# A change to a kernel

A Trainium2 kernel in raw Bass. Each change is traced through the code before it is run; then its result is given, and at the end why.

## The inputs

From the reference program:

~~~python
D_MODEL = 1024
BATCH = 1
SEQ = 512
DEPTH = 2
GRID_W = 64
Q_BLOCK = 128
HEAD_DIM = 64
EPS = 1e-6
A_HEADS = 8
A_KV_HEADS = 2
A_GROUP = A_HEADS // A_KV_HEADS
A_WIDTH = A_HEADS * HEAD_DIM
A_KV_WIDTH = A_KV_HEADS * HEAD_DIM
ROPE_THETA = 10000.0
B_WIDTH = D_MODEL // 2
B_GROUPS = 8
CONV_WIDTH = 31
EVEN_IN = A_WIDTH + 2 * A_KV_WIDTH + 2 * B_WIDTH
EVEN_MIX = A_WIDTH + B_WIDTH
C_HEADS = 8
C_HEAD_DIM = D_MODEL // (2 * C_HEADS)
C_WIDTH = 2 * C_HEADS * C_HEAD_DIM
ODD_IN = 3 * C_WIDTH
REL_BUCKETS = 32
REL_MAX_DIST = 128
MOE_GROUPS = 4
MOE_PER_GROUP = 8
MOE_EXPERTS = MOE_GROUPS * MOE_PER_GROUP
MOE_TOPK = 2
MOE_HIDDEN = 512
MOE_BLOCK = 128
N_EVEN = (DEPTH + 1) // 2
N_ODD = DEPTH // 2
kernel_name = 'hybrid_gqa_conformer_diffattn_hmoe_encoder'
_drawn_inputs = setup_inputs
def setup_inputs(seed: int = 0) -> dict:
    key = jax.random.key(seed)
    ks = jax.random.split(key, 32)
    f32 = jnp.float32
    def nrm(k, shape, scale):
        return jax.random.normal(k, shape, f32) * scale
    def gain(k, shape):
        return 1.0 + 0.02 * jax.random.normal(k, shape, f32)
    D = D_MODEL
    return {
        'x': jax.random.normal(ks[0], (BATCH, SEQ, D), f32),
        'norm_mix': gain(ks[1], (DEPTH, D)),
        'norm_ffn': gain(ks[2], (DEPTH, D)),
        'norm_final': gain(ks[3], (D,)),
        'ev_w_in': nrm(ks[4], (N_EVEN, D, EVEN_IN), D ** -0.5),
        'ev_q_norm': gain(ks[5], (N_EVEN, HEAD_DIM)),
        'ev_k_norm': gain(ks[6], (N_EVEN, HEAD_DIM)),
        'ev_conv_w': nrm(ks[7], (N_EVEN, CONV_WIDTH, B_WIDTH), CONV_WIDTH ** -0.5),
        'ev_conv_b': nrm(ks[8], (N_EVEN, B_WIDTH), 0.02),
        'ev_gn_g': gain(ks[9], (N_EVEN, B_WIDTH)),
        'ev_gn_b': nrm(ks[10], (N_EVEN, B_WIDTH), 0.02),
        'ev_w_out': nrm(ks[11], (N_EVEN, EVEN_MIX, D), EVEN_MIX ** -0.5),
        'od_w_in': nrm(ks[12], (N_ODD, D, ODD_IN), D ** -0.5),
        'od_lam_q1': nrm(ks[13], (N_ODD, C_HEAD_DIM), 0.1),
        'od_lam_k1': nrm(ks[14], (N_ODD, C_HEAD_DIM), 0.1),
        'od_lam_q2': nrm(ks[15], (N_ODD, C_HEAD_DIM), 0.1),
        'od_lam_k2': nrm(ks[16], (N_ODD, C_HEAD_DIM), 0.1),
        'od_subln': gain(ks[17], (N_ODD, 2 * C_HEAD_DIM)),
        'od_w_out': nrm(ks[18], (N_ODD, C_WIDTH, D), C_WIDTH ** -0.5),
        'rel_bias': nrm(ks[19], (REL_BUCKETS, C_HEADS), 0.5),
        'moe_w_group': nrm(ks[20], (DEPTH, D, MOE_GROUPS), D ** -0.5),
        'moe_b_group': nrm(ks[21], (DEPTH, MOE_GROUPS), 0.01),
        'moe_w_expert': nrm(ks[22], (DEPTH, D, MOE_EXPERTS), D ** -0.5),
        'moe_b_expert': nrm(ks[23], (DEPTH, MOE_EXPERTS), 0.01),
        'moe_w1': nrm(ks[24], (DEPTH, MOE_EXPERTS, D, MOE_HIDDEN), D ** -0.5),
        'moe_w3': nrm(ks[25], (DEPTH, MOE_EXPERTS, D, MOE_HIDDEN), D ** -0.5),
        'moe_w2': nrm(ks[26], (DEPTH, MOE_EXPERTS, MOE_HIDDEN, D), MOE_HIDDEN ** -0.5),
    }
def setup_inputs(seed=0):
    import zlib
    import numpy as np
    out = dict(_drawn_inputs(seed))
    spreads = {}
    factors = {'norm_final': 9.07,
     'ev_q_norm': 5.047,
     'ev_k_norm': 4.614,
     'moe_b_group': 15.189,
     'od_subln': 3.725,
     'moe_b_expert': 2.721}
    for name, (base, spread) in spreads.items():
        noise = np.random.default_rng([zlib.crc32(name.encode()), seed]).standard_normal(out[name].shape)
        drawn = base * np.exp(spread * noise) if base else spread * noise
        out[name] = __import__('jax').numpy.asarray(drawn.astype(out[name].dtype))
    for name, factor in factors.items():
        out[name] = (out[name] * factor).astype(out[name].dtype)
    return out
~~~

## The kernel

This version passes the check below. Parts that the changes do not touch are left out, as marked.

~~~python
import math
P = 128
T, D = 512, 1024
TT, KD = T // P, D // P
DEPTH = 2
HD = 64
A_HEADS, A_KV = 8, 2
A_HEADS_PER_KV = A_HEADS // A_KV
CONV_W = 31
C_HEADS = 8
NG, NPG, NE = 4, 8, 32
FH = 512
FK = FH // P
HH = FH // 2
SLOT = 64
NBLK = NE + 2 * T // SLOT
RING = 3
LAM_INIT = 0.8 - 0.6 * math.exp(-0.3 * 1)
NB_L0, NB_L1 = 6, 8
REL = 1024
RB_W = T + 3 * P
# ... lines 22 to 28 stand in the diff
C_W = _at
P_COLS = {}
_at = 0
for _n, _w in (("nmix", 2 * KD), ("nffn", 2 * KD), ("qn", HD), ("kn", HD), ("convw", 4 * CONV_W), ("convb", 4),
               ("gng", 4), ("gnb", 4), ("subln", 1), ("lam", 4 * HD), ("relb", 8),
# ... lines 34 to 37 left out
def build(nc, x, consts, params, bucket, norm_final, ev_w_in, ev_w_out, od_w_in, od_w_out, w1, w3, w2, out):
# ... lines 39 to 43 left out
    ALU, ACT, AX = mybir.AluOpType, mybir.ActivationFunctionType, mybir.AxisListType.X
    ctx = ExitStack()
    with ctx:
        base = (nc.sbuf_base + 127) // 128 * 128
        size_of = {F32: 4, F32R: 4, BF16: 2, I32: 4, U32: 4}
        class Region:
            def __init__(self, at, size):
                self.at, self.end = at, at + size
            def take(self, name, shape, dt=F32):
                n = size_of[dt]
                for s in shape[1:]:
                    n *= s
                n = (n + 31) // 32 * 32
                t = nc.alloc_sbuf_tensor_at(name, shape, dt, offset=self.at)
                self.at += n
                assert self.at <= self.end, name
                return t
        KB = 1024
# ... lines 62 to 66 left out
        ring_at = rows_at + 16 * KB
        tail_at = ring_at + 144 * KB
        tail_size = nc.sbuf_usable_end - tail_at
        X = keep.take("X", [P, TT, D])
# ... lines 71 to 75 left out
        def cst(name):
            a, w = C_COLS[name]
            return CT[:, a:a + w]
# ... lines 79 to 82 left out
        HN = rows.take("HN", [P, TT, D])
        PT = Region(rows_at, 16 * KB).take("PT", [P, 2, TT, T])
# ... lines 85 to 96 left out
        for s in range(RING):
            W13.append(ring.take(f"w13_{s}", [P, 2, KD, FH]))
            W2.append(ring.take(f"w2_{s}", [P, FK, D]))
        hTf = Region(ring_at + 128 * KB, 16 * KB).take("hTf", [P, KD, T])
        YG = Region(ring_at + 96 * KB, 32 * KB).take("YG", [P, 2 * TT, D])
        gfin = Region(ring_at, 4 * KB).take("gfin", [P, D])
        m0 = Region(ring_at + 32 * KB, 112 * KB)
        hi0, lo0 = m0.take("hi0", [P, KD, T], F32R), m0.take("lo0", [P, KD, T], F32R)
# ... lines 105 to 107 left out
        v0 = m0.take("v0", [P, TT, P])
        sg0 = m0.take("sg0", [P, 4, T])
        hpad = m0.take("hpad", [P, 4, T + CONV_W - 1])
        kvT = sg0[:, 0:2, :]
        ctmp = Region(ring_at + 96 * KB, 8 * KB).take("ctmp", [P, 4, T])
# ... lines 113 to 118 stand in the diff
        hi1, lo1 = m1.take("hi1", [P, KD, T], F32R), m1.take("lo1", [P, KD, T], F32R)
        qT1 = m1.take("qT1", [P, 8, T])
        kT1 = m1.take("kT1", [P, 8, T])
        v1 = m1.take("v1", [P, TT, D])
        kz1 = m1.take("kz1", [P, 2, 2, T])
        Wb = m1.take("Wb", [P, 2, RB_W])
        Pm = m1.take("Pm", [P, 2, 2, T])
        osb = m1.take("osb", [P, 3, T])
        tl = Region(tail_at, tail_size)
        bkt = tl.take("bkt", [32, REL])
# ... lines 129 to 134 stand in the diff
        msum = tl.take("msum", [P, 2, T])
        tl = Region(tail_at, tail_size)
        slotsel = tl.take("slotsel", [P, 8, SLOT])
        blksel = tl.take("blksel", [P, 8, NBLK + 1])
        sm = Region(small_at, 8 * KB)
        mx = sm.take("mx", [P, 64])
        nmx = sm.take("nmx", [P, 64])
        ssum = sm.take("ssum", [P, 64])
        rsum = sm.take("rsum", [P, 64])
# ... lines 144 to 149 stand in the diff
        g8 = sm.take("g8", [P, TT, 8])
        gm = sm.take("gm", [P, TT, 8])
        gi = sm.take("gi", [P, TT, 8], U32)
        em = sm.take("em", [P, TT, 8])
        ei = sm.take("ei", [P, TT, 8], U32)
        r4 = sm.take("r4", [P, 12, TT])
        ohg = sm.take("ohg", [P, TT, NG])
        elw = sm.take("elw", [P, TT, NG, NPG])
        elg = sm.take("elg", [P, TT, NPG])
        eid = sm.take("eid", [P, TT, 2])
        OH = sm.take("OH", [P, TT, 2, NE])
        Mb = sm.take("Mb", [P, TT, NE], BF16)
        sm2 = Region(tail_at + 4 * KB, tail_size - 4 * KB)
        pk = sm2.take("pk", [P, TT, 2, NE])
        keep2 = Region(keep.at, keep.end - keep.at)
# ... lines 165 to 168 left out
        idxI = keep2.take("idxI", [SLOT, NBLK + 1], U32)
        icol = keep2.take("icol", [SLOT, 1], U32)
# ... lines 171 to 174 left out
        nbb = keep2.take("nbb", [NE, P], BF16)
        thrm = keep2.take("thrm", [P, 8, 7])
        B = [ctx.enter_context(nc.psum_tensor(f"bank{i}", [P, 512], F32)) for i in range(8)]
        hn_dram = [nc.dram_tensor(f"hn_dram{l}", (T, D), F32, kind="Internal").ap() for l in range(DEPTH)]
        y_dram = [nc.dram_tensor(f"y_dram{l}", (NBLK * SLOT, D), F32, kind="Internal").ap() for l in range(DEPTH)]
# ... lines 180 to 186 stand in the diff
        s_sq, s_rstd, s_hn, s_htps, s_hi, s_lo = (sem(n) for n in ("s_sq", "s_rstd", "s_hn", "s_htps", "s_hi", "s_lo"))
        s_raw = [sem("s_raw0"), sem("s_raw1")]
# ... lines 189 to 195 stand in the diff
        s_qktr, s_qk = sem("s_qktr"), sem("s_qk")
        s_gmean, s_gcen, s_gsq, s_gvar, s_grs, s_gnr, s_gy = (sem(n) for n in ("s_gmean", "s_gcen", "s_gsq", "s_gvar", "s_grs", "s_gnr", "s_gy"))
        s_s = [sem("s_s0"), sem("s_s1")]
        s_mx = [sem("s_mx0"), sem("s_mx1")]
# ... lines 200 to 208 stand in the diff
        s_ps2, s_kz, s_kzz, s_wb = sem("s_ps2"), sem("s_kz"), sem("s_kzz"), [sem("s_wb0"), sem("s_wb1")]
        s_osb, s_osq, s_ms, s_ors, s_on = (sem(n) for n in ("s_osb", "s_osq", "s_ms", "s_ors", "s_on"))
        s_hfa, s_hfd = sem("s_hfa"), sem("s_hfd")
        s_oln, s_orms = sem("s_oln"), sem("s_orms")
        s_mix = [sem("s_mix0"), sem("s_mix1")]
        def sems2(name):
            return [sem(f"{name}_{l}") for l in range(DEPTH)]
        s_hnst, s_lgps, s_lgT, s_lgtr, s_rt, s_M, s_gexp, s_rank, s_cnt, s_nb, s_bst, s_sel, s_idx, s_tabs = (
            sem(n) for n in ("s_hnst", "s_lgps", "s_lgT", "s_lgtr", "s_rt", "s_M", "s_gexp", "s_rank", "s_cnt", "s_nb", "s_bst",
                             "s_sel", "s_idx", "s_tabs"))
        s_w13 = [[sem(f"s_w13_{l}_{s}") for s in range(RING)] for l in range(DEPTH)]
        s_w2 = [[sem(f"s_w2_{l}_{s}") for s in range(RING)] for l in range(DEPTH)]
# ... lines 221 to 223 left out
        s_yg = [sem(f"s_yg_{j}") for j in range(2 * TT)]
        s_all = sem("s_all")
        s_mo = sems2("s_mo")
        s_out, s_cbf, s_y0 = sem("s_out"), sem("s_cbf"), sem("s_y0")
# ... lines 228 to 246 left out
        def split_hi(act, G, k):
# ... lines 248 to 257 left out
            act.activation(whi[:, u % 4, 0:w], raw[:, c % 2, k % 4, 0:w], ACT.Copy).then_inc(s_uhi, 1)
        def split_lo(dve, G, k):
# ... lines 260 to 263 left out
            dve.tensor_tensor(wlo[:, u % 4, 0:w], raw[:, c % 2, k % 4, 0:w],
                              whi[:, u % 4, 0:w].bitcast(F32), ALU.subtract).then_inc(s_ulo, 1)
        def dense(pe, G, hi, lo, after=None, chunk=None):
# ... lines 267 to 271 left out
            for k in range(KD):
# ... lines 273 to 276 left out
                for a in range(n_banks):
                    b = B[4 * (G % 2) + a][:, :]
                    t = slice(a * P, a * P + P)
                    for n, (wp, xp) in enumerate(((whi, hi), (wlo, hi), (whi, lo))):
# ... lines 281 to 284 left out
                        last = pe.matmul(b, lhsT, rhs, start=(k == 0 and n == 0), stop=(k == KD - 1 and n == 2))
# ... lines 286 to 305 left out
        def _(sp):
            for t in range(TT):
                sp.dma_start(X[:, t, :], x[0, t * P:t * P + P, :]).then_inc(s_x[t], 16)
            sp.dma_start(CT[:, :], consts).then_inc(s_const, 16)
            sp.dma_start(PR[:, :], params).then_inc(s_const, 16)
            load_group(sp, 0)
            sp.dma_start(bkt[:, :], bucket).then_inc(s_bkt, 16)
            load_group(sp, 1)
            sp.wait_ge(s_line, 2)
            sp.dma_start(skew_dram, line[:, :].unsqueeze(1).broadcast_to([8, P, REL])).then_inc(s_line_st, 16)
# ... lines 316 to 324 left out
            for l in range(DEPTH):
# ... lines 326 to 330 left out
                else:
# ... lines 332 to 340 left out
                    for h in range(2, C_HEADS):
                        sp.wait_ge(s_mx[1], 8 * (h - 1))
                        load_bias(sp, h)
                    load_group(sp, NB_L0 + NB_L1 - 1)
                if l == 0:
                    sp.wait_ge(s_cat[0], 8)
                    sp.wait_ge(s_y0, 32)
                else:
                    sp.wait_ge(s_o[1], C_HEADS)
# ... lines 350 to 369 left out
                    load_w2(l, s, e)
                with sp.Fori(1, NE // RING) as i:
                    for s in range(RING):
                        refill(s, sp.snap(i * RING + s))
                for e in range(NE // RING * RING, NE):
# ... lines 375 to 381 stand in the diff
            ident = cst("ident")
            pe.wait_ge(s_const, 32)
            def transposes(i, after=None):
                for k in range(KD):
                    for t in range(TT):
                        if k == 0:
                            pe.wait_ge(s_hn, TT * i + t + 1)
                        last = pe.transpose(B[k][:, t * P:t * P + P], HN[:, t, k * P:k * P + P], ident)
                    last.then_inc(s_htps, 1)
                    if after and k in after:
                        after[k]()
            def mixer0():
                transposes(0)
                pe.wait_ge(s_lo, KD)
                pe.wait_ge(s_bkt, 16)
# ... lines 397 to 399 left out
                def kv_transposes():
                    pe.wait_ge(s_line, 2)
                    for j in range(2):
                        pe.wait_ge(s_kvT, j + 1)
                        for t in range(TT):
                            last = pe.transpose(B[6 + j][:, t * P:t * P + P], kvT[:, j, t * P:t * P + P], ident)
                        last.then_inc(s_kvtr, 1)
                for G in range(4):
                    dense(pe, G, hi0, lo0, {3: kv_transposes} if G == 2 else None)
# ... lines 409 to 411 left out
                for j in range(5):
                    for t in range(TT):
                        last = pe.transpose(B[j][:, t * P:t * P + P], zqk[:, t, j * P:j * P + P], ident)
                    last.then_inc(s_qktr, 1)
                pe.wait_ge(s_qk, 8)
                N = A_HEADS * TT
                for n in range(N + 4):
                    if n < N:
                        h, qt = n // TT, n % TT
                        if n >= 2:
                            pe.wait_ge(s_exp[0], n - 1)
                        pe.matmul(B[n % 2][:, :], qT0[:, h // 2, qt * P:qt * P + P], kz0[:, h // A_HEADS_PER_KV, h % 2, :],
# ... lines 424 to 430 stand in the diff
                            last = pe.transpose(B[2 + m % 2][:, kt * P:kt * P + P], P0[:, m % 3, kt * P:kt * P + P], ident)
# ... lines 432 to 446 stand in the diff
                    else:
                        pe.wait_ge(s_convp, c - DVE_CHUNKS + 1)
                    if c >= 1:
                        pe.wait_ge(s_gcen, c)
                    pe.matmul(B[6][:, :], cst("blk64"), sg0[:, c, :], start=True, stop=True).then_inc(s_gmean, 1)
                def group_variance(c):
# ... lines 453 to 458 stand in the diff
                group_mean(0)
                dense(pe, 4, hi0, lo0, {c: (lambda c=c: group_variance(c)) for c in range(4)}, s_cat[0])
                dense(pe, 5, hi0, lo0)
            def mixer1():
                transposes(2)
# ... lines 464 to 468 left out
                def head_output(h, kts):
                    for kt in kts:
# ... lines 471 to 474 left out
                        last = pe.matmul(B[6][:, :], v1[:, kt, h * P:h * P + P], PT[:, h % 2, kt, :],
                                         start=kt == 0, stop=kt == TT - 1)
                    if kt == TT - 1:
                        last.then_inc(s_o[1], 1)
                def mean_squares(h):
# ... lines 480 to 482 left out
                    pe.matmul(B[7][:, :], cst("mean128"), osq[:, :], start=True, stop=True).then_inc(s_ms, 1)
                N = C_HEADS * TT
                for n in range(N + 4):
                    if n < N:
                        h, qt = n // TT, n % TT
                        if qt == 0:
                            pe.wait_ge(s_kz, 2 * (h + 1))
                        for m in range(2):
                            if n >= 2:
                                pe.wait_ge(s_mx[1], 2 * (n - 2) + m + 1)
                            pe.matmul(B[2 * m + n % 2][:, :], qT1[:, h, qt * P:qt * P + P], kz1[:, h % 2, m, :],
# ... lines 494 to 500 stand in the diff
                            last = pe.transpose(B[4 + m % 2][:, kt * P:kt * P + P], Am[:, m % 2, kt * P:kt * P + P], ident)
                        last.then_inc(s_tr[1], 1)
                    if n >= 7:
                        h, kt = (n - 7) // TT, (n - 7) % TT
# ... lines 505 to 508 left out
                dense(pe, 12, hi1, lo1, {1: lambda: mean_squares(C_HEADS - 1)}, s_cat[1])
                dense(pe, 13, hi1, lo1)
            def router(l):
# ... lines 512 to 519 left out
                for t in range(TT):
                    last = pe.transpose(B[1][:, t * 64:t * 64 + NG + NE], logT[:, t * P:t * P + P], ident[0:NG + NE, 0:NG + NE])
                last.then_inc(s_lgtr, 1)
                pe.wait_ge(s_M, l + 1)
                pe.wait_ge(s_cbf, 3)
                for t in range(TT):
                    for u in range(t + 1):
                        last = pe.matmul(B[2][:, t * NE:t * NE + NE], cbf[:, 0 if u == t else 1, :], Mb[:, u, :],
                                         start=u == 0, stop=u == t)
                last.then_inc(s_rank, 1)
                for t in range(TT):
                    last = pe.matmul(B[3][0:NE, 0:1], Mb[:, t, :], cbf[:, 1, 0:1], start=t == 0, stop=t == TT - 1)
                last.then_inc(s_cnt, 1)
# ... lines 533 to 535 left out
                for j in range(8):
                    last = pe.matmul(B[5][0:SLOT, 0:NBLK + 1], slotsel[:, j, :], blksel[:, j, :], start=j == 0, stop=j == 7)
                last.then_inc(s_idx, 1)
            def experts(l):
                pe.wait_ge(s_tabs, l + 1)
                def row_transposes():
                    pe.transpose(B[0][:, 0:P], xg2[:, 0:P], ident)
                    for k in range(1, KD):
                        last = pe.transpose(B[0][:, k * SLOT:k * SLOT + SLOT], xg[:, k * P:k * P + P], ident[0:SLOT, 0:SLOT])
# ... lines 545 to 549 left out
                def expert(e, s, use):
# ... lines 551 to 553 left out
                    with pe.Fori(b0, b1) as b:
                        pe.wait_ge(s_w13[l][s], 32 * use)
                        pe.wait_ge(s_xT[l], b + 2)
                        for c in range(2):
                            for k in range(KD):
                                for j in range(2):
                                    last = pe.matmul(B[(1, 4)[c]][j * SLOT:j * SLOT + SLOT, 0:HH], xT[:, k, :],
                                                     W13[s][:, j, k, c * HH:c * HH + HH], start=k == 0, stop=k == KD - 1)
                            last.then_inc(s_g1[l], 1)
                        for c in range(2):
# ... lines 564 to 571 left out
                            for k in range(2 * c, 2 * c + 2):
                                for j in range(2):
                                    last = pe.matmul(B[3][j * SLOT:j * SLOT + SLOT, :], hT[:, k, :], W2[s][:, k, j * 512:j * 512 + 512],
# ... lines 575 to 589 left out
        def _(act):
            def rms(i, ready):
# ... lines 592 to 596 left out
                if i == 0:
                    act.wait_ge(s_const, 32)
                act.wait_ge(s_sq, (TT + 1) * i + TT)
                act.activation(stats[:, 4:8], stats[:, 0:4], ACT.Ln, scale=1.0 / D, bias=cst("eps6")).then_inc(s_sq, 1)
# ... lines 601 to 618 left out
            def mixer0():
# ... lines 620 to 622 left out
                for j in range(2):
                    act.wait_ge(s_line_mm, j + 1)
                    act.activation(line[:, j * 512:j * 512 + 512], B[6 + j][0:8, :], ACT.Copy).then_inc(s_line, 1)
# ... lines 626 to 628 left out
                def kv():
                    for a in range(2):
                        act.wait_ge(s_gdone, 4 + 2 * a + 2)
                        act.activation(kvT[:, a, :], B[4 + a][:, :], ACT.Copy).then_inc(s_kvT, 1)
# ... lines 633 to 636 left out
                def head_rstd():
                    act.wait_ge(s_zss, 1)
                    act.activation(ssq[:, :], ssq[:, :], ACT.Ln, scale=1.0 / HD, bias=cst("eps6")).then_inc(s_zsq, 1)
# ... lines 640 to 642 left out
                for j in range(4):
                    act.wait_ge(s_qktr, j + 1)
                    act.activation(qT0[:, j, :], B[j][:, :], ACT.Copy).then_inc(s_qk, 1)
                act.wait_ge(s_qktr, 5)
                act.wait_ge(s_gfree[1], 8)
                def product(i):
                    w, c = pool_taps[i]
                    if i >= 6:
                        act.wait_ge(s_cadd, i - 5)
                    if w == 0:
                        ins = act.activation(sg0[:, c, :], hpad[:, c, 0:T], ACT.Identity, scale=conv_w[:, c, 0:1], bias=par("convb")[:, c:c + 1])
                    else:
# ... lines 655 to 661 stand in the diff
                        act.wait_ge(s_nmx[0], n + 1)
                        if n >= 3:
                            act.wait_ge(s_tr[0], n - 2)
# ... lines 665 to 681 stand in the diff
                    if c >= 2:
                        act.wait_ge(s_gvar, c - 1)
                    act.activation(P0[:, c % 2, :], sg0[:, c, :], ACT.Square).then_inc(s_gsq, 1)
                    act.wait_ge(s_gvar, c + 1)
                    act.activation(hpad[:, c, 0:T], B[7][:, :], ACT.Ln, bias=cst("eps5")).then_inc(s_grs, 1)
# ... lines 687 to 689 left out
                for c in range(4):
# ... lines 691 to 694 left out
                    act.activation(hi0[:, 4 + c, :], hpad[:, c, 0:T], ACT.Copy).then_inc(s_cathi[0], 1)
                splits(4, ks=range(4, KD))
                splits(5)
            def mixer1():
# ... lines 699 to 714 left out
                N = C_HEADS * TT
                for n in range(N + 12):
                    if n >= 11 and n % TT == 3 and n < N + 8:
                        h = (n - 11) // TT
                        if h >= 3:
                            act.wait_ge(s_cat[1], h - 2)
                        act.wait_ge(s_o[1], h + 1)
                        act.activation(osb[:, h % 3, :], B[6][:, :], ACT.Copy).then_inc(s_osb, 1)
                    if n < N:
                        act.wait_ge(s_nmx[1], n + 1)
                        for m in range(2):
                            act.activation(Pm[:, n % 2, m, :], Pm[:, n % 2, m, :], ACT.Exp, bias=nmx[:, 2 * n % 64 + m:2 * n % 64 + m + 1],
                                           accum_out=ssum[:, 2 * n + m:2 * n + m + 1]).then_inc(s_exp[1], 1)
                    m = n - 3
                    if 0 <= m < N:
                        h, qt = m // TT, m % TT
                        act.wait_ge(s_tr[1], m + 1)
                        if h >= 2 and qt == 0:
                            act.wait_ge(s_o[1], h - 1)
                        act.activation(PT[:, h % 2, :, qt * P:qt * P + P], B[4 + m % 2][:, :].rearrange("p (k q) -> p k q", k=TT),
                                       ACT.Copy).then_inc(s_pt[1], 1)
# ... lines 736 to 743 left out
                    if n >= 13 and n % TT == 1:
# ... lines 745 to 748 left out
                        act.activation(msum[:, h % 2, :], B[7][:, :], ACT.Copy).then_inc(s_ors, 1)
# ... lines 750 to 803 left out
        def _(dve):
            dve.wait_ge(s_const, 32)
            lp = par("lam").rearrange("p (j d) -> p j d", j=4)
            for j in range(2):
                dve.tensor_tensor_reduce(out=(ssum, rsum)[j][:, :], in0=lp[:, 2 * j, :], in1=lp[:, 2 * j + 1, :], scale=1.0, scalar=0.0,
                                         op0=ALU.mult, op1=ALU.add, accum_out=lamt[:, j:j + 1]).then_inc(s_lam, 1)
            for j, name in enumerate(("tri", "ones", "triexp")):
                w = C_COLS[name][1]
                dve.tensor_copy(cbf[:, j, 0:w], cst(name)).then_inc(s_cbf, 1)
            def normalise(i):
                dve.wait_ge(s_rstd, i + 1)
                for t in range(TT):
                    dve.tensor_scalar(HN[:, t, :], X[:, t, :], stats[:, 8 + t:9 + t], None, ALU.mult).then_inc(s_hn, 1)
            def mixer_input(i, l, hi, lo):
                for k in range(KD):
                    dve.wait_ge(s_hi, KD * (i // 2) + k + 1)
                    dve.scalar_tensor_tensor(out=lo[:, k, :], in0=B[k][:, :], scalar=par("nmix")[:, l * KD + k:l * KD + k + 1],
                                             in1=hi[:, k, :].bitcast(F32), op0=ALU.mult, op1=ALU.subtract).then_inc(s_lo, 1)
# ... lines 822 to 839 left out
            def mixer0():
# ... lines 841 to 844 left out
                dve.tensor_tensor(lamt[:, 4:5], lamt[:, 2:3], lamt[:, 3:4], ALU.subtract).then_inc(s_lam, 1)
                dve.wait_ge(s_lam, 4)
                dve.tensor_scalar(lamt[:, 5:6], lamt[:, 4:5], LAM_INIT, None, ALU.add).then_inc(s_lam, 1)
                dve.tensor_scalar(lamt[:, 7:8], par("subln"), 1.0 - LAM_INIT, None, ALU.mult).then_inc(s_lam, 1)
                splits(1)
                taps_done = [0]
                def conv(n):
                    for _ in range(n):
# ... lines 853 to 856 left out
                        if i >= DVE_CHUNKS:
                            dve.wait_ge(s_conv, i - DVE_CHUNKS + 1)
                        else:
                            dve.wait_ge(s_gfree[1], 8)
                        if w == 0:
                            ins = dve.tensor_scalar(sg0[:, c, :], hpad[:, c, 0:T], conv_w[:, c, 0:1], par("convb")[:, c:c + 1], ALU.mult, ALU.add)
                        else:
                            ins = dve.scalar_tensor_tensor(out=sg0[:, c, :], in0=hpad[:, c, w:w + T], scalar=conv_w[:, c, w:w + 1],
                                                           in1=sg0[:, c, :], op0=ALU.mult, op1=ALU.add)
                        ins.then_inc(s_conv if w < CONV_W - 1 else s_convd, 1)
# ... lines 867 to 871 left out
                def head_squares():
                    dve.wait_ge(s_zsq, 1)
                    dve.tensor_reduce(ssq[:, :], ropetmp[:, :, :].rearrange("p t (h d) -> p (t h) d", d=HD), AX, ALU.add).then_inc(s_zss, 1)
                def head_scale():
                    dve.wait_ge(s_zrs, 1)
                    z3 = zqk[:, :, :].rearrange("p t (h d) -> p (t h) d", d=HD)
# ... lines 878 to 884 stand in the diff
                        g = gc[:, j, t, :].unsqueeze(1).broadcast_to([P, n, HD])
                        dve.tensor_tensor(v, v, g, ALU.mult).then_inc(s_zn, 1)
                dve.wait_ge(s_zn, 9)
                dve.tensor_tensor(zqk[:, :, :], zqk[:, :, :], ropetmp[:, :, :], ALU.add).then_inc(s_rope, 1)
                dve.wait_ge(s_gfree[0], 8)
                dve.wait_ge(s_zero0, 2)
                evacuate(3, lambda a, b: dve.tensor_tensor(hpad[:, a, 15:15 + T], b[:, :], sg0[:, a, :], ALU.mult))
                dve.wait_ge(s_qktr, 5)
                dve.wait_ge(s_zero0, 1)
                for kv_ in range(A_KV):
# ... lines 895 to 920 stand in the diff
                    dve.wait_ge(s_gmean, c + 1)
                    dve.tensor_tensor(sg0[:, c, :], sg0[:, c, :], B[6][:, :], ALU.subtract).then_inc(s_gcen, 1)
                for c in range(4):
                    dve.wait_ge(s_gnr, 4)
                    dve.tensor_tensor(sg0[:, c, :], sg0[:, c, :], hpad[:, c, 0:T], ALU.mult).then_inc(s_gnr, 1)
                for c in range(4):
                    dve.wait_ge(s_cathi[0], 4 + c + 1)
                    dve.tensor_tensor(lo0[:, 4 + c, :], hpad[:, c, 0:T], hi0[:, 4 + c, :].bitcast(F32), ALU.subtract).then_inc(s_cat[0], 1)
# ... lines 929 to 932 left out
            def mixer1():
# ... lines 934 to 937 left out
                splits(8, lambda: evacuate(7, lambda a, b: dve.tensor_scalar(qT1[:, 4 + a, :], b[:, :], HD ** -0.5, None, ALU.mult)))
# ... lines 939 to 942 left out
                N = C_HEADS * TT
                def difference(m):
                    i = 2 * m
                    dve.wait_ge(s_exp[1], 2 * m + 2)
                    dve.reciprocal(rsum[:, i:i + 2], ssum[:, i:i + 2]).then_inc(s_rs[1], 1)
                    dve.wait_ge(s_rs[1], m + 1)
                    dve.tensor_scalar(Pm[:, m % 2, 1, :], Pm[:, m % 2, 1, :], rsum[:, i + 1:i + 2], lamt[:, 5:6], ALU.mult, ALU.mult
                                      ).then_inc(s_ps2, 1)
                    dve.wait_ge(s_ps2, m + 1)
# ... lines 952 to 958 stand in the diff
                def head_lo(h):
                    dve.wait_ge(s_cathi[1], h + 1)
                    dve.scalar_tensor_tensor(out=lo1[:, h, :], in0=osb[:, h % 3, :], scalar=lamt[:, 7:8], in1=hi1[:, h, :].bitcast(F32),
                                             op0=ALU.mult, op1=ALU.subtract).then_inc(s_cat[1], 1)
                def heads(n):
# ... lines 964 to 968 left out
                            head_lo(h)
                for n in range(N):
                    h, qt = n // TT, n % TT
                    if qt == 0:
                        dve.wait_ge(s_wb[h % 2], 16 * (h // 2 + 1))
# ... lines 974 to 980 stand in the diff
                                                 accum_out=mx[:, 2 * n + m:2 * n + m + 1]).then_inc(s_mx[1], 1)
                    dve.wait_ge(s_mx[1], 2 * n + 2)
                    dve.tensor_scalar(nmx[:, 2 * n:2 * n + 2], mx[:, 2 * n:2 * n + 2], -1.0, None, ALU.mult).then_inc(s_nmx[1], 1)
                    if n >= 1:
                        difference(n - 1)
                    heads(n)
                difference(N - 1)
                for n in range(N, N + 13):
                    if n == N + 4:
# ... lines 990 to 995 left out
            def router(l):
# ... lines 997 to 1038 left out
                dve.tensor_tensor(r4[:, 4, :], em[:, :, 1], em[:, :, 0], ALU.subtract).then_inc(s_rt, 1)
# ... lines 1040 to 1060 left out
                link(dve.tensor_tensor(nbk[:, 1:8], nbk[:, 0:1].broadcast_to([NE, 7]), cst("thr")[0:NE, :], ALU.is_gt))
                link(dve.tensor_reduce(nbk[:, 8:9], nbk[:, 1:8], AX, ALU.add))
                link(dve.tensor_scalar(nbk[:, 9:10], nbk[:, 8:9], 1.0, None, ALU.add))
                dve.tensor_copy(nbb[:, :], nbk[:, 9:10].broadcast_to([NE, P])).then_inc(s_nb, 1)
# ... lines 1065 to 1068 left out
                link(dve.tensor_tensor(thrm[:, :, :], bcast(rk[:, 0, :], 7), cst("thr").unsqueeze(1).broadcast_to([P, 8, 7]), ALU.is_ge))
# ... lines 1070 to 1081 left out
                for t in range(TT):
                    last = dve.tensor_scalar(blksel[:, 2 * t:2 * t + 2, :], blksel[:, 2 * t:2 * t + 2, :], cst("tok")[:, t:t + 1], None, ALU.mult)
                    if t < TT - 1:
                        count(last)
                last.then_inc(s_sel, 1)
                dve.wait_ge(s_idx, l + 1)
                dve.tensor_copy(idxI[:, :], B[5][0:SLOT, 0:NBLK + 1]).then_inc(s_tabs, 1)
# ... lines 1089 to 1093 left out
            def experts(l):
                tot = dve.snap(dve.value_load(blkI[0:1, NE:NE + 1], min_val=NE, max_val=NBLK))
                gain = bcast(par("nffn")[:, l * KD:l * KD + KD], SLOT)
                def rows():
                    dve.tensor_tensor(xT[:, :, :], B[0][:, :].rearrange("p (k s) -> p k s", k=KD), gain, ALU.mult).then_inc(s_xT[l], 1)
                dve.wait_ge(s_xtr[l], 1)
                rows()
                with dve.Fori(0, tot) as b:
                    for c in range(2):
                        dve.wait_ge(s_sg[l], 2 * b + c + 1)
                        dve.tensor_tensor(hh[:, c * HH:c * HH + HH], B[(1, 4)[c]][SLOT:P, 0:HH], sgate[SLOT:P, c * HH:c * HH + HH], ALU.mult
# ... lines 1105 to 1107 left out
            def combine(l):
                for t in range(TT):
                    for j in range(2):
# ... lines 1111 to 1113 left out
                        dve.scalar_tensor_tensor(out=X[:, t, :], in0=YG[:, 2 * t + j, :], scalar=wgt[:, t, j:j + 1], in1=X[:, t, :],
                                                 op0=ALU.mult, op1=ALU.add).then_inc(s_mo[l], 1)
            for l in range(DEPTH):
                (mixer0, mixer1)[l]()
                router(l)
# ... lines 1119 to 1125 stand in the diff
        @block.gpsimd
        def _(pool):
            pool.memset(kz0[:, :, :, :], 0.0).then_inc(s_zero0, 1)
            pool.memset(hpad[:, :, :], 0.0).then_inc(s_zero0, 1)
            pool.memset(zeros[:, :], 0.0).then_inc(s_zero0, 1)
            pool.wait_ge(s_const, 32)
            for j, g in enumerate(("qn", "kn")):
                pool.tensor_tensor(gc[:, j, :, :], cst("ropec").rearrange("p (t d) -> p t d", t=TT),
                                   par(g).unsqueeze(1).broadcast_to([P, TT, HD]), ALU.mult).then_inc(s_tab, 1)
                sv = cst("ropes").rearrange("p (t h two s) -> p t h two s", t=TT, two=2, s=16)
                ov = gs[:, j, :, :].rearrange("p t (h two s) -> p t h two s", two=2, s=16)
# ... lines 1137 to 1145 stand in the diff
                    dst = ropetmp[:, t, a * HD:(a + n) * HD].rearrange("p (h g two s) -> p h g two s", g=2, two=2, s=16)
                    tab = gs[:, j, t, :].rearrange("p (g two s) -> p g two s", two=2, s=16)
                    for o in range(2):
                        last = pool.tensor_tensor(dst[:, :, :, o, :], src[:, :, :, 1 - o, :],
                                                  tab[:, :, o, :].unsqueeze(1).broadcast_to([P, n, 2, 16]), ALU.mult)
            last.then_inc(s_r2, 1)
            pool.wait_ge(s_zero0, 3)
            for l in range(DEPTH):
                pool.dma_start(y_dram[l][NE * SLOT:NBLK * SLOT, :].rearrange("(p a) (h n) -> p (a h) n", p=P, n=T),
                               zeros[:, :].unsqueeze(1).broadcast_to([P, (NBLK - NE) * SLOT // P * D // T, T])).then_inc(s_y0, 16)
            for i, (w, c) in enumerate(pool_taps):
# ... lines 1157 to 1162 left out
                last = w == CONV_W - 1
                pool.tensor_tensor(sg0[:, c, :], sg0[:, c, :], ctmp[:, i % 4, :], ALU.add).then_inc(s_convp if last else s_cadd, 1)
            def experts(l):
# ... lines 1166 to 1179 left out
                pool.tensor_tensor(passed[:, :], CT[:, 0:1], CT[:, 0:1], ALU.mult).then_inc(s_all, 1)
# ... lines 1181 to 1191 left out
            for h in range(C_HEADS):
                if h >= 2:
                    pool.wait_ge(s_s[1], 8 * (h - 1))
                for m in range(2):
                    pool.tensor_copy(kz1[m * HD:m * HD + HD, h % 2, m, :], kT1[m * HD:m * HD + HD, h, :]).then_inc(s_kz, 1)
            experts(1)
def shape_constants():
    import numpy as np
    c = np.zeros((P, C_W), np.float32)
    def put(name, value):
        a, w = C_COLS[name]
        c[:, a:a + w] = value
    p = np.arange(P)
    put("ident", np.eye(P))
    put("blk64", (p[:, None] // 64 == p[None, :] // 64) / 64.0)
    put("mean128", 1.0 / P)
# ... lines 1208 to 1213 stand in the diff
    put("eps6", 1e-6)
    put("eps5", 1e-5)
    tok = np.arange(T)
    inv = 10000.0 ** (-np.arange(16) / 16.0)
    ang = np.concatenate([np.tile((tok // 64)[:, None] * inv, 2), np.tile((tok % 64)[:, None] * inv, 2)], axis=1)
    sign = np.tile(np.repeat([-1.0, 1.0], 16), 2)
    put("ropec", np.cos(ang).reshape(TT, P, HD).transpose(1, 0, 2).reshape(P, -1))
    put("ropes", (np.sin(ang) * sign).reshape(TT, P, HD).transpose(1, 0, 2).reshape(P, -1))
# ... lines 1222 to 1228 left out
def pack_params(d):
    import numpy as np
    pr = np.zeros((P, P_W), np.float32)
    def put(name, value, rows=P):
        a, w = P_COLS[name]
        pr[:rows, a:a + w] = value
# ... lines 1235 to 1265 left out
~~~

## The check

Each version is built for the chip and then run in the instruction-level simulator with its race detector on. The run must end, and the outputs must be finite and agree with the reference within bounds. A version can fail by a data race, a semaphore race, a deadlock, NaN or inf, wrong values, a read of memory that it has not written, or a refusal by the build. The simulator fills memory that was never written with NaN and refuses most reads of bytes that still belong to an earlier tile.

## Change 1, to the kernel above

~~~diff
--- before.py
+++ after.py
@@ -22,7 +22,7 @@
 C_COLS = {}
 _at = 0
 for _n, _w in (("ident", P), ("blk64", P), ("mean128", P), ("tri", P), ("ones", P), ("triexp", NE + 1),
-               ("thr", 7), ("iota", SLOT), ("tok", TT), ("eps6", 1), ("eps5", 1),
+               ("sel2", P), ("thr", 7), ("iota", SLOT), ("tok", TT), ("eps6", 1), ("eps5", 1),
                ("ropec", TT * HD), ("ropes", TT * HD)):
     C_COLS[_n] = (_at, _w)
     _at += _w
@@ -113,6 +113,7 @@
         qT0 = m0.take("qT0", [P, 4, T])
         zeros = m0.take("zeros", [P, T])
         kz0 = m0.take("kz0", [P, A_KV, 2, T])
+        rsT = Region(ring_at + 104 * KB, 2 * KB).take("rsT", [2, T])
         m1 = Region(ring_at, 144 * KB)
         raw1 = m1.take("raw1", [P, 2, 4, 512])
         whi1, wlo1 = m1.take("whi1", [P, 4, 512], F32R), m1.take("wlo1", [P, 4, 512], F32R)
@@ -129,6 +130,7 @@
         line = tl.take("line", [8, REL])
         tl = Region(tail_at, tail_size)
         P0 = tl.take("P0", [P, 3, T])
+        oc = tl.take("oc", [P, 2, T])
         tl = Region(tail_at, tail_size)
         Am = tl.take("Am", [P, 2, T])
         osq = tl.take("osq", [P, T])
@@ -144,6 +146,7 @@
         ssq = sm.take("ssq", [P, 40])
         gc = sm.take("gc", [P, 2, TT, HD])
         gs = sm.take("gs", [P, 2, TT, HD])
+        rbc = sm.take("rbc", [P, T])
         sm = Region(small_at, 8 * KB)
         logT = sm.take("logT", [NG + NE, T])
         lg = sm.take("lg", [P, TT, NG + NE])
@@ -180,7 +183,7 @@
         skew_dram = nc.dram_tensor("skew_dram", (8, P, REL), F32, kind="Internal").ap()
         def sem(name):
             return ctx.enter_context(nc.semaphore(name))
-        s_const, s_bkt, s_gfin = sem("s_const"), sem("s_bkt"), sem("s_gfin")
+        s_const, s_bkt = sem("s_const"), sem("s_bkt")
         s_x = [sem(f"s_x_{t}") for t in range(TT)]
         s_line_mm, s_line, s_line_st = sem("s_line_mm"), sem("s_line"), sem("s_line_st")
         s_lam = sem("s_lam")
@@ -189,7 +192,7 @@
         s_uhi, s_ulo, s_used = sem("s_uhi"), sem("s_ulo"), sem("s_used")
         s_gdone = sem("s_gdone")
         s_gfree = [sem("s_gfree0"), sem("s_gfree1")]
-        s_tab, s_tab2, s_zero0, s_conv, s_convd = sem("s_tab"), sem("s_tab2"), sem("s_zero0"), sem("s_conv"), sem("s_convd")
+        s_tab, s_zero0, s_conv, s_convd = sem("s_tab"), sem("s_zero0"), sem("s_conv"), sem("s_convd")
         s_kvT, s_kvtr = sem("s_kvT"), sem("s_kvtr")
         s_cprod, s_cadd, s_convp = sem("s_cprod"), sem("s_cadd"), sem("s_convp")
         s_zsq, s_zss, s_zrs, s_zn, s_r2, s_rope = (sem(n) for n in ("s_zsq", "s_zss", "s_zrs", "s_zn", "s_r2", "s_rope"))
@@ -200,9 +203,10 @@
         s_nmx = [sem("s_nmx0"), sem("s_nmx1")]
         s_exp = [sem("s_exp0"), sem("s_exp1")]
         s_rs = [sem("s_rs0"), sem("s_rs1")]
-        s_pn = [sem("s_pn0"), sem("s_pn1")]
+        s_pn1 = sem("s_pn1")
         s_tr = [sem("s_tr0"), sem("s_tr1")]
         s_pt = [sem("s_pt0"), sem("s_pt1")]
+        s_rps, s_rsb, s_oc = (sem(n) for n in ("s_rps", "s_rsb", "s_oc"))
         s_o = [sem("s_o0"), sem("s_o1")]
         s_cathi = [sem("s_cathi0"), sem("s_cathi1")]
         s_cat = [sem("s_cat0"), sem("s_cat1")]
@@ -375,7 +379,7 @@
                     refill(e % RING, e)
             tot = sp.snap(sp.value_load(blkI[0:1, NE:NE + 1], min_val=NE, max_val=NBLK))
             sp.wait_ge(s_g2[1], tot)
-            sp.dma_start(gfin[:, :], norm_final.rearrange("(a d) -> a d", a=1).broadcast_to([P, D])).then_inc(s_gfin, 16)
+            sp.dma_start(gfin[:, :], norm_final.rearrange("(a d) -> a d", a=1).broadcast_to([P, D])).then_inc(s_bkt, 16)
             sp.wait_ge(s_out, 16 * TT)
         @block.tensor
         def _(pe):
@@ -424,7 +428,7 @@
                                   start=True, stop=True).then_inc(s_s[0], 1)
                     m = n - 2
                     if 0 <= m < N:
-                        pe.wait_ge(s_pn[0], m + 1)
+                        pe.wait_ge(s_exp[0], m + 1)
                         if m >= 2:
                             pe.wait_ge(s_pt[0], m - 1)
                         for kt in range(TT):
@@ -432,15 +436,23 @@
                         last.then_inc(s_tr[0], 1)
                     if n >= 4 and (n - 4) % 8 == 7:
                         j = (n - 4) // 8
+                        pe.wait_ge(s_rs[0], j + 1)
+                        if j:
+                            pe.wait_ge(s_rsb, 2 * j - 1)
+                        for qt in range(TT):
+                            last = pe.transpose(B[6][0:2, qt * P:qt * P + P], rsum[:, 8 * j + qt:8 * j + 8:TT], ident)
+                        last.then_inc(s_rps, 1)
                         pe.wait_ge(s_pt[0], 8 * j + 8)
                         if j >= 2:
-                            pe.wait_ge(s_cat[0], j - 1)
+                            pe.wait_ge(s_oc, j - 1)
                         kv = 2 * j // A_HEADS_PER_KV
                         for kt in range(TT):
                             for o in range(2):
                                 last = pe.matmul(B[4 + j % 2][o * HD:o * HD + HD, :], v0[:, kt, kv * HD:kv * HD + HD],
                                                  PT[:, o, kt, :], start=kt == 0, stop=kt == TT - 1)
                         last.then_inc(s_o[0], 1)
+                        pe.wait_ge(s_rsb, 2 * j + 1)
+                        pe.matmul(B[7][:, :], cst("sel2")[0:2, :], rsT[:, :], start=True, stop=True).then_inc(s_rps, 1)
                 def group_mean(c):
                     if c < DVE_CHUNKS:
                         pe.wait_ge(s_convd, c + 1)
@@ -453,6 +465,8 @@
                     pe.wait_ge(s_gsq, c + 1)
                     if c >= 1:
                         pe.wait_ge(s_grs, c)
+                    else:
+                        pe.wait_ge(s_rsb, 8)
                     pe.matmul(B[7][:, :], cst("blk64"), P0[:, c % 2, :], start=True, stop=True).then_inc(s_gvar, 1)
                     if c < 3:
                         group_mean(c + 1)
@@ -494,7 +508,7 @@
                                       start=True, stop=True).then_inc(s_s[1], 1)
                     m = n - 2
                     if 0 <= m < N:
-                        pe.wait_ge(s_pn[1], m + 1)
+                        pe.wait_ge(s_pn1, m + 1)
                         if m >= 2:
                             pe.wait_ge(s_pt[1], m - 1)
                         for kt in range(TT):
@@ -655,7 +669,7 @@
                         ins = act.activation(ctmp[:, i % 4, :], hpad[:, c, w:w + T], ACT.Copy, scale=conv_w[:, c, w:w + 1])
                     ins.then_inc(s_cprod, 1)
                 N = A_HEADS * TT
-                for n in range(N + 3):
+                for n in range(N + 6):
                     for i in range(2 * n, min(2 * n + 2, len(pool_taps))):
                         product(i)
                     if n < N:
@@ -665,17 +679,27 @@
                         act.activation(P0[:, n % 3, :], B[n % 2][:, :], ACT.Exp, scale=HD ** -0.5, bias=nmx[:, n:n + 1],
                                        accum_out=ssum[:, n:n + 1]).then_inc(s_exp[0], 1)
                     m = n - 3
-                    if m >= 0:
+                    if 0 <= m < N:
                         h, qt = m // TT, m % TT
                         act.wait_ge(s_tr[0], m + 1)
                         if h >= 2:
                             act.wait_ge(s_o[0], h // 2)
                         act.activation(PT[:, h % 2, :, qt * P:qt * P + P], B[2 + m % 2][:, :].rearrange("p (k q) -> p k q", k=TT),
                                        ACT.Copy).then_inc(s_pt[0], 1)
-                        if m % 8 == 0 and m > 0 or m == N - 1:
-                            j = (m - 1) // 8
-                            act.wait_ge(s_o[0], j + 1)
-                            act.activation(hi0[:, j, :], B[4 + j % 2][:, :], ACT.Copy).then_inc(s_cathi[0], 1)
+                    if n >= 11 and n % 8 == 3:
+                        j = (n - 11) // 8
+                        act.wait_ge(s_rps, 2 * j + 1)
+                        act.activation(rsT[:, :], B[6][0:2, :], ACT.Copy).then_inc(s_rsb, 1)
+                    if n >= 12 and n % 8 == 4:
+                        j = (n - 12) // 8
+                        act.wait_ge(s_rps, 2 * j + 2)
+                        if j:
+                            act.wait_ge(s_oc, j)
+                        act.activation(rbc[:, :], B[7][:, :], ACT.Copy).then_inc(s_rsb, 1)
+                    if n >= 13 and n % 8 == 5:
+                        j = (n - 13) // 8
+                        act.wait_ge(s_oc, j + 1)
+                        act.activation(hi0[:, j, :], oc[:, j % 2, :], ACT.Copy).then_inc(s_cathi[0], 1)
                 splits(4, ks=range(4))
                 for c in range(4):
                     act.wait_ge(s_gcen, c + 1)
@@ -878,7 +902,7 @@
                     dve.tensor_tensor(z3, z3, bcast(ssq[:, :], HD), ALU.mult).then_inc(s_zn, 1)
                 splits(3, then={1: head_squares, 2: head_scale})
                 dve.wait_ge(s_r2, 1)
-                dve.wait_ge(s_tab, 2)
+                dve.wait_ge(s_tab, 6)
                 for t in range(TT):
                     for j, (a, n) in enumerate(((0, A_HEADS), (A_HEADS, A_KV))):
                         v = rope_in[:, t, a:a + n, :]
@@ -895,26 +919,30 @@
                     for o in range(2):
                         dve.tensor_copy(kz0[o * HD:o * HD + HD, kv_, o, :], B[4][kv_ * HD:kv_ * HD + HD, :]).then_inc(s_qk, 1)
                 N = A_HEADS * TT
-                def normalise_p(m):
-                    dve.wait_ge(s_exp[0], m + 1)
-                    dve.reciprocal(rsum[:, m:m + 1], ssum[:, m:m + 1]).then_inc(s_rs[0], 1)
-                    dve.wait_ge(s_rs[0], m + 1)
-                    dve.tensor_scalar(P0[:, m % 3, :], P0[:, m % 3, :], rsum[:, m:m + 1], None, ALU.mult).then_inc(s_pn[0], 1)
+                def cat_scale(j):
+                    dve.wait_ge(s_rsb, 2 * j + 2)
+                    dve.wait_ge(s_o[0], j + 1)
+                    if j >= 2:
+                        dve.wait_ge(s_cathi[0], j - 1)
+                    dve.tensor_tensor(oc[:, j % 2, :], B[4 + j % 2][:, :], rbc[:, :], ALU.mult).then_inc(s_oc, 1)
                 def cat_lo(j):
                     dve.wait_ge(s_cathi[0], j + 1)
-                    dve.tensor_tensor(lo0[:, j, :], B[4 + j % 2][:, :], hi0[:, j, :].bitcast(F32), ALU.subtract).then_inc(s_cat[0], 1)
-                for n in range(N):
-                    dve.wait_ge(s_s[0], n + 1)
-                    dve.reduce_max(mx[:, n:n + 1], B[n % 2][:, :], AX).then_inc(s_mx[0], 1)
-                    dve.wait_ge(s_mx[0], n + 1)
-                    dve.tensor_scalar(nmx[:, n:n + 1], mx[:, n:n + 1], -HD ** -0.5, None, ALU.mult).then_inc(s_nmx[0], 1)
+                    dve.tensor_tensor(lo0[:, j, :], oc[:, j % 2, :], hi0[:, j, :].bitcast(F32), ALU.subtract).then_inc(s_cat[0], 1)
+                for n in range(N + 7):
+                    if n < N:
+                        dve.wait_ge(s_s[0], n + 1)
+                        dve.reduce_max(mx[:, n:n + 1], B[n % 2][:, :], AX).then_inc(s_mx[0], 1)
+                        dve.wait_ge(s_mx[0], n + 1)
+                        dve.tensor_scalar(nmx[:, n:n + 1], mx[:, n:n + 1], -HD ** -0.5, None, ALU.mult).then_inc(s_nmx[0], 1)
                     conv(2)
-                    if n >= 1:
-                        normalise_p(n - 1)
-                    if n >= 12 and n % 8 == 4:
-                        cat_lo(n // 8 - 1)
-                normalise_p(N - 1)
-                cat_lo(3)
+                    if n >= 8 and n % 8 == 0:
+                        j = n // 8 - 1
+                        dve.wait_ge(s_exp[0], n)
+                        dve.reciprocal(rsum[:, 8 * j:8 * j + 8], ssum[:, 8 * j:8 * j + 8]).then_inc(s_rs[0], 1)
+                    if n >= 13 and n % 8 == 5:
+                        cat_scale((n - 13) // 8)
+                    if n >= 14 and n % 8 == 6:
+                        cat_lo((n - 14) // 8)
                 conv(len(dve_taps))
                 splits(4, ks=range(4))
                 for c in range(4):
@@ -952,7 +980,7 @@
                     if m >= 2:
                         dve.wait_ge(s_tr[1], m - 1)
                     dve.scalar_tensor_tensor(out=Am[:, m % 2, :], in0=Pm[:, m % 2, 0, :], scalar=rsum[:, i:i + 1],
-                                             in1=Pm[:, m % 2, 1, :], op0=ALU.mult, op1=ALU.subtract).then_inc(s_pn[1], 1)
+                                             in1=Pm[:, m % 2, 1, :], op0=ALU.mult, op1=ALU.subtract).then_inc(s_pn1, 1)
                 def head_norm(h):
                     dve.wait_ge(s_orms, h // 2 + 1)
                     dve.tensor_tensor(osb[:, h % 3, :], osb[:, h % 3, :], msum[:, h % 2, :], ALU.mult).then_inc(s_on, 1)
@@ -974,7 +1002,7 @@
                     for m in range(2):
                         dve.wait_ge(s_s[1], 2 * n + m + 1)
                         if n >= 2:
-                            dve.wait_ge(s_pn[1], n - 1)
+                            dve.wait_ge(s_pn1, n - 1)
                         o = (TT - 1 - qt) * P
                         dve.tensor_tensor_reduce(out=Pm[:, n % 2, m, :], in0=B[2 * m + n % 2][:, :], in1=Wb[:, h % 2, o:o + T],
                                                  scale=1.0, scalar=-3.0e38, op0=ALU.add, op1=ALU.max,
@@ -1119,7 +1147,7 @@
                 experts(l)
                 combine(l)
             dve.wait_ge(s_rstd, 5)
-            dve.wait_ge(s_gfin, 16)
+            dve.wait_ge(s_bkt, 32)
             for t in range(TT):
                 dve.scalar_tensor_tensor(out=HN[:, t, :], in0=X[:, t, :], scalar=stats[:, 8 + t:9 + t], in1=gfin[:, :],
                                          op0=ALU.mult, op1=ALU.mult).then_inc(s_hn, 1)
@@ -1137,9 +1165,9 @@
                 gv = swapped_halves(par(g))
                 for o in range(2):
                     pool.tensor_tensor(ov[:, :, :, o, :], sv[:, :, :, o, :], gv[:, :, 1 - o, :].unsqueeze(1).broadcast_to([P, TT, 2, 16]),
-                                       ALU.mult).then_inc(s_tab2, 1)
+                                       ALU.mult).then_inc(s_tab, 1)
             pool.wait_ge(s_zn, 1)
-            pool.wait_ge(s_tab2, 4)
+            pool.wait_ge(s_tab, 6)
             for t in range(TT):
                 for j, (a, n) in enumerate(((0, A_HEADS), (A_HEADS, A_KV))):
                     src = zqk[:, t, a * HD:(a + n) * HD].rearrange("p (h g two s) -> p h g two s", g=2, two=2, s=16)
@@ -1208,6 +1236,7 @@
     put("tri", p[:, None] < p[None, :])
     put("ones", 1.0)
     put("triexp", p[:, None] < np.arange(NE + 1)[None, :])
+    put("sel2", p[:, None] == p[None, :] // 64)
     put("thr", SLOT * (1.0 + np.arange(7)))
     put("iota", np.arange(SLOT))
     put("tok", p[:, None] + P * np.arange(TT)[None, :])
~~~

### Trace

1. Diff walk.
- The constants gain `sel2`, 128 columns.
- `rsT` [2,T] is at ring+104 KB. `oc` [P,2,T] follows `P0` in the tail. `rbc` [P,T] follows `gs` in small.
- `s_gfin` folds into `s_bkt` (DVE waits 32), and `s_tab2` folds into `s_tab` (waits of 6).
- `s_pn[0]` goes and `s_pn[1]` is renamed `s_pn1`. `s_rps`, `s_rsb`, `s_oc` are new.
- PE transposes raw exponentials after `s_exp[0]`, transposes `rsum` into B[6], and multiplies `sel2` by `rsT` into B[7].
- `group_variance(0)` waits `s_rsb` 8.
- ACT runs N+6 trips with `rsT`, `rbc` and `hi0` steps. DVE runs N+7 trips with a batched reciprocal, `cat_scale` and `cat_lo`.

2. Semaphore total: `s_gfin`, `s_tab2` and one `s_pn` leave, three names arrive. The net is zero.

3. `s_tab`: per j there is one `gc` increment and two from the `o` loop, so 3 × 2 = 6. All come from the pool queue, and both waits want the full 6. The old DVE wait needed only the two `gc` increments; 6 covers them.

4. `s_bkt`: could PE's wait for 16 be met by the `gfin` load? That load is issued after `sp.wait_ge(s_g2[1], tot)`, long after PE passed `pe.wait_ge(s_bkt, 16)` in mixer0. DVE's 32 needs both full transfers. Separate in time and ordered.

5. Small region in bytes: mx, nmx, ssum, rsum 1024; ssq 160; gc 2048; gs 2048, making 5280. `rbc` ends at 7328, below 8192. `rbc` overlaps the router's `Mb` (5216 to 5472), written after the mixer by DVE, which by then knows `rbc`'s last read, `cat_scale(3)`, complete: `cat_lo(3)` waits for `s_cathi[0]` 4, which ACT raises behind `s_oc` 4.

6. Tail: `P0` 6144 + `oc` 4096 = 10240. The other layout is Am 4096 + osq 2048 + msum 4096 = 10240, so it fits. `oc` covers bytes 6144 to 8192 of `line`, which a DMA reads. `P0[2]` already covers `line` at 4096 to 6144 and is written by ACT at n=2. The first `cat_scale` follows it through `s_rsb` 2. No ACT-side wait for that DMA is printed; what orders ACT's writes behind it is in lines left out.

7. `rsT` placement: m0 starts at 32 KB, and hi0 and lo0 end at 64 KB. The next three lines are left out. From v0 on, the takes are 2048+8192+8672+8192+2048+8192 = 37344 bytes, so v0 starts no later than about 107.5 KB. `ctmp` at 96 to 104 KB must already alias something dead after `s_qktr` 5. A 10 KB `zqk` at 96 to 106 KB would match that wait and put `rsT` in its last 2 KB. ACT writes `rsT` after `act.wait_ge(s_qktr, 5)`. The exact address cannot be confirmed.

8. `sel2` adds 512 bytes to CT. CT goes from 1262 to 1390 columns, 5560 bytes. The size of `keep` is in lines left out, so no total can be formed.

9. P0 rotation: ACT writes `P0[n%3]` after `s_tr[0]` ≥ n-2, the transpose of n-3. PE transposes m after `s_exp[0]` ≥ m+1. The removed DVE step was the only other accessor. Closed by `act.wait_ge(s_tr[0], n - 2)`.

10. Reciprocal trips: n=8, 16, 24, 32 give j=0..3, with `s_exp[0]` ≥ 8(j+1), covering ssum columns 8j to 8j+7. Does n=32 fall in range? The loop runs to 38, so yes. PE asks `s_rs[0]` ≥ j+1 at n=11, 19, 27, 35.

11. Indexing: `rsum[:, 8j+qt:8j+8:TT]` gives columns 8j+qt and 8j+qt+4, two for every qt. Those are heads 2j and 2j+1. Output is B[6][0:2, 128 columns]. `sel2` has 1 where p == column//64, so B[7] rows 0-63 hold head 2j and rows 64-127 head 2j+1. PV writes head 2j+o to rows o*64. The columns are queries in both. Values agree: division commutes with the sum over keys. Exponentials are at most 1, so the sums stay finite.

12. B[6] and B[7] before j=0: group 3 used them. PE has waited on `s_exp[0]`, and ACT's exponentials follow `act.wait_ge(s_gfree[1], 8)`, four frees each for groups 1 and 3. Their evacuation is therefore ordered.

13. `s_rps` runs tr0=1, mm0=2, tr1=3, ..., mm3=8; `s_rsb` runs rsT0=1, rbc0=2, ..., rbc3=8.
- B[6] rewrite at j waits 2j-1, the copy of j-1.
- B[7] rewrite waits 2j+1, past rbc of j-1 (2j).
- rsT rewrite waits `s_rps` 2j+1, past the matmul reading it (2j); the Trainium skill on TensorE says matmuls complete in program order.
- rbc rewrite waits `s_oc` j.
All four closed by count.

14. B[4+j%2]: PE at j≥2 waits `s_oc` ≥ j-1, the only reader of j-2. `oc[j%2]` at j≥2 waits `s_cathi[0]` ≥ j-1; its other reader, `cat_lo(j-2)`, is earlier on DVE, with later DVE results already waited on through `s_mx`.

15. Deadlock, first round. PE n=11 needs pt 8, from ACT n=10, which needs transpose 7 (PE n=9) and nmx 11. PE then increments `s_o[0]` and blocks on `s_rsb` 1. ACT n=11 needs nmx 12 (score 11 already issued), tr 9 (PE n=10) and, for h=2, `s_o[0]` 1, raised before PE blocks. It then copies `rsT`. DVE n=13 needs `s_rsb` 2 from ACT n=12. ACT n=13 needs `s_oc` 1, and DVE n=13 posted nmx 14 before `cat_scale`. DVE n=14 needs cathi 1 from ACT n=13. No cycle.

16. Middle, j=2: PE n=27 needs `s_oc` 1 (DVE 13) and `s_rsb` 3 (ACT 19). ACT n=28 needs `s_oc` 2 (DVE 21). DVE n=29 needs cathi 1. Advances.

17. Last: PE n=35 needs `s_rs[0]` 4 from DVE n=32, which needs exp 32 from ACT n=31. ACT 35, 36, 37 are below 38, DVE 37 and 38 below 39. ACT's `0 <= m < N` keeps the copies at 32. The product slots reached index 69 before, so 76 slots lose none.

18. After attention: B[6] in `group_mean(0)` follows PE's own wait for `s_rsb` 7. B[7] has `pe.wait_ge(s_rsb, 8)`. `dense(pe, 5)` on B[4..7] follows `s_cat[0]`, hence `cat_scale`. The weight refill over `rsT` follows `s_cat[0]` 8, which traces back to `s_rps` 8.

19. Operands: `cat_scale` reads one PSUM tensor and one SBUF tensor, which VectorE allows; B[6][0:2] and `rsT` start at partition 0; the matmul has K=2, M=128, N=512, one bank.

20. Forecast: no fault follows from the printed lines. The riskiest new access is `rsT` in reused ring memory, ordered by `s_qktr` 5 at its start and the `s_rps`/`s_rsb` counts afterwards. What remains uncertain is the left-out layout and the size of `keep`. The version is expected to pass.

Verdict before the run: it passes the check (chance of passing: 87 in 100).

### Result

The version passed the check. It also gave the right result on a Trainium2 chip.

## Why change 1 passed

A near version read memory that it had not written, or went out of bounds:

~~~text
RuntimeError: Attempt to read data for sbuf tensor v0_79 (id: 37) accessed memory that's potentially conflicting with
  - rbc_87 (line 57, 
~~~

From that version to this one:

~~~diff
--- before.py
+++ after.py
@@ -115,5 +115,4 @@
         kz0 = m0.take("kz0", [P, A_KV, 2, T])
         rsT = Region(ring_at + 104 * KB, 2 * KB).take("rsT", [2, T])
-        rbc = Region(ring_at + 106 * KB, 2 * KB).take("rbc", [P, T])
         m1 = Region(ring_at, 144 * KB)
         raw1 = m1.take("raw1", [P, 2, 4, 512])
@@ -148,4 +147,5 @@
         gc = sm.take("gc", [P, 2, TT, HD])
         gs = sm.take("gs", [P, 2, TT, HD])
+        rbc = sm.take("rbc", [P, T])
         sm = Region(small_at, 8 * KB)
         logT = sm.take("logT", [NG + NE, T])
~~~

The easiest break was where `rbc` lives. ACT writes it once per head pair (`act.activation(rbc[:, :], B[7][:, :], ACT.Copy)`), while PE still reads `v0` as stationary operand in later rounds, up to j=3. The near version took `rbc` at `ring_at + 106 * KB`, 2 KB long. The message says a read of `v0_79` touched memory conflicting with `rbc_87`, so those bytes belonged to `v0`. The printed takes agree: from `v0` to `kz0` they need 37344 bytes below `ring_at` + 144 KB, so `v0` starts no later than 110112 bytes (about 107.5 KB), inside 106 to 108 KB. The read was likely the PV matmul of a round after the first copy.

Here `rbc = sm.take("rbc", [P, T])` follows `gs`, in bytes 5280 to 7328 of the 8 KB region, clear of `v0`. `rsT` stays at 104 to 106 KB in both versions; this version's pass shows no conflict there.

Reuse of `rbc` is held by `act.wait_ge(s_oc, j)` before each rewrite and `dve.wait_ge(s_rsb, 2 * j + 2)` before each read. The rule is the check's: bytes of one tile must not be overwritten while it is still to be read. On a chip such an overwrite would feed broadcast reciprocals of the row sums to the PV matmul in place of values; not run.

The trace in hindsight. The forecast was right. Step 5 decided it: `rbc` ends at 7328 of 8192 bytes and meets only `Mb`, written later. Steps 13 and 14 closed reuse of `rsT`, `rbc`, B[4] to B[7] and `oc`; steps 15 to 17 showed the rounds advance. Step 7 bounded `v0` correctly, and its guess that `zqk` ends at 106 KB fits the near version's message, though the take lines stay unprinted. It did not remark that `v0` bars the space after `rsT`. Steps 6, 7, 8, 12 and 18 leaned partly on left-out lines (what orders ACT behind the DMA that reads `line`, the layout, the size of `keep`, the evacuation counts, the refill). The passing run shows no fault from them in the simulator, and the chip run gave the right result.

To carry over. When a change places a new buffer at a hand-computed offset inside reused memory, add up the takes of the neighbouring region and check which tile there is still read in later rounds, before counting semaphores.
